# Two transformer blocks with windowed attention, convolution, feed-forward layers and RMS normalisation

A Trainium2 kernel in raw Bass, and a series of changes to it. Each change is traced through the code, then its result is given.

`Plan` builds one ordered list of jobs, and five engine programs walk that list, each issuing its own part of every job. Weights stream through `UNITS_HELD` = 3 slots and are split into high and low parts. Dense results use the PSUM banks in `dense_bank`, scores use `score_bank`, transposes alternate between the two banks of `turn_bank`, and value products and norms use `value_bank`; a ring of `Z_RING` = 5 SBUF buffers carries intermediates. Cross-engine order comes only from semaphores, many of whose expected counts `Signal.will` assigns in list order. At the end VectorE spreads the inverse root over a diagonal, TensorE multiplies it into `score_bank[0]`, VectorE scales the eight tiles of `x`, and SP stores them.

## The inputs

The reference program's inputs, by name, type and shape:

~~~text
x: float32 [1, 512, 1024]
norm_mix: float32 [1, 1024]
w_in: float32 [1, 1024, 4352]
b_gate: float32 [1, 2048]
sink: float32 [1, 8]
rpb: float32 [1, 8, 15, 31]
w_proj_a: float32 [1, 512, 1024]
w_proj_b: float32 [1, 512, 1024]
w_out: float32 [1, 1024, 1024]
norm_mlp: float32 [1, 1024]
w_up: float32 [1, 1024, 4096]
w_down: float32 [1, 4096, 1024]
norm_final: float32 [1024]
ffn1_norm_2: float32 [2, 1024]
ffn1_wg_2: float32 [2, 1024, 2816]
ffn1_wu_2: float32 [2, 1024, 2816]
ffn1_wd_2: float32 [2, 2816, 1024]
mix_norm_2: float32 [2, 1024]
w_in_2: float32 [2, 1024, 2304]
conv_w_2: float32 [2, 3, 512]
attn_sink_2: float32 [2, 8]
w_out_2: float32 [2, 1024, 1024]
ffn2_norm_2: float32 [2, 1024]
ffn2_wg_2: float32 [2, 1024, 2816]
ffn2_wu_2: float32 [2, 1024, 2816]
ffn2_wd_2: float32 [2, 2816, 1024]
final_norm_2: float32 [1024]
~~~

## The kernel

This version passes the check below. Parts that the changes do not touch are left out, as marked.

~~~python
from contextlib import ExitStack
from dataclasses import dataclass
import numpy as np
from concourse import mybir
F32 = mybir.dt.float32
F32R = mybir.dt.float32r
ALU = mybir.AluOpType
ACT = mybir.ActivationFunctionType
AX_X = mybir.AxisListType.X
P = 128
TOKENS = 512
D_MODEL = 1024
HEAD = 64
HEADS = 8
KV_HEADS = 2
GROUP = HEADS // KV_HEADS
BLOCK = 128
BLOCKS = TOKENS // BLOCK
KT = D_MODEL // P
FF_CHUNK = 8
FF_RING = FF_CHUNK + 2
FF1_TILES = 4096 // P
FF2_TILES = 2816 // P
LAYERS_2 = 2
EPS = 1e-6
SCALE = HEAD ** -0.5
MASKED = 1e30
UNIT = KT * P
UNITS_HELD = 3
Z_RING = 5
WARMING = 11
GRID_W = 64
GRID_R = TOKENS // GRID_W
WIN_W = 16
BLOCK_C = BLOCK // GRID_R
SPAN_C = 2 * BLOCK_C
REL_C = 31
REL_PAD = (BLOCK_C - 1 + SPAN_C) * GRID_R
REL_ROWS = GRID_R * HEADS
FINAL = 8
HALF_BLOCK = BLOCK // 2
WINDOW_1 = [(max(0, i - 1) * BLOCK, (min(BLOCKS, i + 2) - max(0, i - 1)) * BLOCK) for i in range(BLOCKS)]
WINDOW_2 = [(max(0, i - 1) * BLOCK, (i + 1 - max(0, i - 1)) * BLOCK) for i in range(BLOCKS)]
WINDOW_B = [(0, BLOCK + HALF_BLOCK)] + [(i * BLOCK - HALF_BLOCK, 2 * BLOCK) for i in (1, 2)] + \
           [((BLOCKS - 1) * BLOCK - HALF_BLOCK, BLOCK + HALF_BLOCK)]
CHUNKS_V = [(j * BLOCK, BLOCK) for j in range(BLOCKS)]
CHUNKS_VB = [(0, HALF_BLOCK)] + [(j * BLOCK - HALF_BLOCK, BLOCK) for j in range(1, BLOCKS)] + \
            [(TOKENS - HALF_BLOCK, HALF_BLOCK)]
def whole_chunks(windows):
    return [[(s // BLOCK + c, c * BLOCK, BLOCK) for c in range(n // BLOCK)] for s, n in windows]
KEYS = {"a": WINDOW_1, "b": WINDOW_B, "c0": WINDOW_2, "c1": WINDOW_2}
CHUNKS = {"a": whole_chunks(WINDOW_1), "c0": whole_chunks(WINDOW_2), "c1": whole_chunks(WINDOW_2),
          "b": [[(i, 0, CHUNKS_VB[i][1]), (i + 1, CHUNKS_VB[i][1], CHUNKS_VB[i + 1][1])] for i in range(BLOCKS)]}
SINK = {"a": 0, "b": None, "c0": 1, "c1": 2}
BUFFERS = {"a": 1, "b": 1, "c0": 2, "c1": 2}
MIX_NORM = {"a": 0, "c0": 3, "c1": 6}
GAIN = {0: 0, 1: 1, 3: 4, 4: 5, 5: 6, 6: 7, 7: 8}
class Signal:
    def __init__(self, handle, step=1):
        self.s, self.step, self.value, self.at = handle, step, 0, {}
    def will(self, key):
        assert key not in self.at, key
        self.value += self.step
        self.at[key] = self.value
    def __getitem__(self, key):
        return self.at[key]
class Once:
    def __init__(self, engine):
        self.e, self.had = engine, {}
    def wait_ge(self, semaphore, value):
        if value > self.had.get(semaphore.name, 0):
            self.had[semaphore.name] = value
            self.e.wait_ge(semaphore, value)
# ... lines 74 to 82 left out
class Plan:
    SIGNALS = {
# ... lines 85 to 92 left out
        "project": ("project_hi",), "project_lo": ("project_lo",),
        "gate": ("gated",), "merge_a": (), "merge_b": ("merged", "mg_hi", "mg_lo"), "residual": (),
        "relu": ("positive_squared", "act_hi", "act_lo"), "silu": ("silued",), "product": ("product", "act_hi", "act_lo"),
        "conv_c": (), "conv_h": ("conv_u",), "conv_own": ("conv_own",), "conv_earlier": ("conv_back_1", "conv_back_2"),
        "conv_b": ("conv_out",), "conv_hi": ("project_hi",), "conv_lo": ("project_lo",), "pad_conv": ("conv_padded",),
        "score": ("scored", "biased"), "mask_bias": ("bias_half", "bias_masked"), "softmax": ("sink_shift",),
        "exps": ("exped",), "turn": ("turned", "turn_copied"), "multiply": ("multiplied",),
        "normalise": ("row_total", "row_inv", "normalised"), "turn_out": ("turned", "y_hi"), "y_lo": ("y_lo",),
        "neg_sinks": ("neg_sinks",), "rel_bias": ("rel_spread",), "far_1": (), "far_2": (),
        "warm_root": (), "output": ("norm_summed", "rooted", "inverted"),
    }
    OF_SINKS = ("sink_shift", "row_total")
    def __init__(self, signals, units):
        self.sig, self.units, self.jobs = signals, units, []
        self.results, self.z_uses, self.banks = [], [], {}
        self.split_job, self.lo_by, self.unit_result = "split_v", {}, {}
        self.hidden, self.hidden_until = {}, []
        self.turns, self.values, self.scores, self.groups, self.chunks = [], [], [], {}, {}
        self.slot, self.beside = 0, []
        self.current, self.ready_results, self.pending_norm = 0, [], None
        self.h_last, self.x_result, self.phase_result = {}, {}, {}
    def add(self, job, key=(), r=None, z=None):
        self.jobs.append((job, key, r, z))
        for name in self.SIGNALS[job]:
            if name not in self.OF_SINKS or SINK[key[0]] is not None:
                self.sig[name].will(key)
        if r is not None and job not in ("k_step", "k_last"):
            self.sig["evacuated"].will(r)
    def value(self, name, key):
        return self.sig[name].s, self.sig[name].at[key]
    def later(self, slots, job, *key):
        self.beside.append((self.slot + slots, job, key))
        self.beside.sort(key=lambda step: step[0])
    def next_slot(self):
        while self.beside and self.beside[0][0] <= self.slot:
            self.run(*self.beside.pop(0)[1:])
        self.slot += 1
    def finish_beside(self):
        while self.beside:
            self.run(*self.beside.pop(0)[1:])
# ... lines 133 to 162 left out
    def z(self, name, key):
        self.z_uses.append((name, key))
        return len(self.z_uses) - 1
    def z_free(self, j):
        name, key = self.z_uses[j - Z_RING]
        return self.value(name, key)
    def split(self, u):
        self.lo_by[u] = f"w_added{u % UNITS_HELD}" if self.split_job == "split_g" else "w_lo_v"
        self.add(self.split_job, u)
        if self.split_job == "split_g":
            self.sig[self.lo_by[u]].will(u)
    def next_unit(self, r, slots=1):
        u = self.current
        self.unit_result[u] = r
        self.current += 1
        if u + UNITS_HELD < len(self.units):
            self.add("fetch", u + UNITS_HELD)
            self.later(slots, "split", u + UNITS_HELD)
    def result(self, unit, k_tiles, columns, source, bank=None):
        r = len(self.results)
        if bank is None:
            bank = (r if r < UNITS_HELD else r - 1) % 3
        self.results.append(Result(unit, k_tiles, columns, source, bank, self.banks.get(bank)))
        self.banks[bank] = r
        return r
    def steps(self, r, ks, slots=True):
        for k in ks:
            last = k == self.results[r].k_tiles - 1
            self.add("k_last" if last else "k_step", k, r)
            if last:
                self.sig["mm_done"].will(r)
            elif slots:
                self.next_slot()
    def dense(self, k_tiles, columns, source, closes_unit=True, bank=None, slots=1):
        r = self.result(self.current, k_tiles, columns, source, bank)
        self.steps(r, range(k_tiles))
        if closes_unit:
            self.next_unit(r, slots)
        self.next_slot()
        return r
    def dense_pair(self, k_tiles, source):
        pair = [self.result(self.current + n, k_tiles, 0, source) for n in range(2)]
        for r in pair:
            self.steps(r, range(k_tiles - 1))
        for r in pair:
            self.steps(r, [k_tiles - 1])
            self.next_unit(r, 0)
            self.next_slot()
        return pair
    def dense_h(self, s):
        if self.ready_results:
            return self.ready_results.pop(0)
        r = self.dense(KT, 0, ("h", s), slots=4 if s in MIX_NORM.values() else 1)
        self.h_last[s] = r
        if self.pending_norm is not None:
            self.norm(self.pending_norm)
            self.pending_norm = None
        return r
    def dense_first(self):
        results = [self.result(u, KT, 0, ("h", 0)) for u in range(UNITS_HELD)]
        for k in range(KT):
            self.add("h_tile", (0, k))
# ... lines 225 to 228 left out
            for r in results:
                self.steps(r, [k], slots=False)
        for r in results:
            self.steps(r, range(KT // 2, KT), slots=False)
            if r == results[-1]:
                self.norm(0)
            self.next_unit(r)
            self.next_slot()
            self.next_slot()
        self.ready_results = [*results, self.dense(KT, 0, ("h", 0), bank=3, slots=4)]
        self.h_last[0] = self.ready_results[-1]
    def norm(self, s):
        if s != 2:
            self.values.append(("rooted", s))
            self.add("norm", s, None, self.z("rms_inv", s))
            return
        self.values.append(("first_rooted", ()))
        self.turns.append(("norm_twice", s))
        self.add("norm_twice", s, None, (self.z("rooted", s), self.z("rms_inv", s)))
        self.later(12, "norm_first")
        for m in range(KT):
            self.later(16 + 4 * m, "rescale", m)
    def square(self, s, m):
        if m == 0:
            self.add("square_first", (s, m))
        else:
            self.add("square" if s > 0 else "square_zero", (s, m), None, self.z("square_sum", (s, m)))
    def norm_tile(self, s, m):
        self.add("h_tile", (s, m))
        self.square(s, m)
        if s == 2:
            if m == 0:
                self.add("scaled_first", (s, m))
            else:
                self.add("scaled", (s, m), None, self.z("scaled_sum", (s, m)))
    def output_norm_tile(self, m):
        if m < KT - 1:
            self.square(FINAL, m)
        else:
            self.add("square_last", (FINAL, m), None, self.z("norm_summed", FINAL))
        if m == KT - 2:
            self.add("warm_root")
    def stack(self, s, what):
        r = self.dense_h(s)
        self.add("stack", (s, what), r, self.z("stacked_lo", (s, what)))
        self.later(2, "stack_lo", s, what)
    def project_v(self, s, t, first):
        r = self.dense_h(s)
        starts = range(0, len(CHUNKS_V if t is None else CHUNKS_VB), 4)
        self.add("v_evac", (s, t), r, self.z("turned", (s, t, starts[-1])))
        for n, c in enumerate(starts):
            self.later(first + 2 * n, "v_turn", s, t, c)
    def project(self, s, what, t):
        r = self.dense_h(s)
        self.add("project", (what, t), r, self.z("project_lo", (what, t)))
        self.later(4 if what == "kb" else 2, "project_lo", what, t)
    def qkv_gqa(self, s, after_v):
        self.stack(s, "k")
        self.project_v(s, None, after_v)
        for t in range(4):
            self.stack(s, t)
    def attend(self, name, first, period, delay):
        for i in range(BLOCKS):
            chunks = range(len(CHUNKS[name][i]))
            for g in range(2):
                at = first + period * (2 * i + g)
                for n in range(GROUP):
                    self.later(at + n, "score", name, i, g, n)
                for c in chunks:
                    self.later(at + delay + 2 * c, "turn", name, i, g, c)
                for c in chunks:
                    self.later(at + delay + 3 + 2 * c, "multiply", name, i, g, c)
            self.later(at + delay + 2 * len(chunks) + 5, "turn_out", name, i)
    def out_projection(self, source, s):
        for m in range(KT):
            self.residual(m, self.dense(KT, 0, source))
            self.norm_tile(s, m)
    def residual(self, m, r):
        self.add("residual", m, r)
        self.results[r].x_before = self.x_result.get(m)
        self.x_result[m] = r
# ... lines 310 to 342 left out
                self.add("merge_b", m, r, self.z("mg_lo", m))
        self.out_projection(("mg",), 1)
        self.pending_norm = 1
    def second_mixer(self, layer):
        s, name = 3 + 3 * layer, f"c{layer}"
        self.phase_result[s] = len(self.results) - 1
        self.add("far_2", layer)
        self.add("pad_conv", layer)
        self.pending_norm = s
        self.qkv_gqa(s, 9)
        self.split_job = "split_g"
        self.attend(name, 5, 10, 11)
        for f in range(4):
            key = (layer, f)
            self.add("conv_c", key, self.dense_h(s))
            r = self.dense_h(s)
            self.add("conv_h", key, r, self.z("conv_u", key))
            self.later(3, "conv_own", *key)
            self.later(5, "conv_earlier", *key)
# ... lines 362 to 400 left out
    def hidden_free(self, key):
        s, t = key
        place = self.hidden[key]
        return self.phase_result[s] if t < FF_RING else self.hidden_until[place - FF_RING]
# ... lines 405 to 417 left out
def half(n):
    return slice(HEAD * n, HEAD * n + HEAD)
def block(i):
    return slice(i * BLOCK, (i + 1) * BLOCK)
def by_column(ap):
    return ap.rearrange("p (r c) -> p c r", r=GRID_R)
def column_major(ap):
    return ap.rearrange("p (c r) -> p c r", r=GRID_R)
def place(name, h):
    return h if name == "b" else 2 * (h % GROUP) + h // GROUP
def value_head(name, h):
    return h if name == "b" else h // GROUP
def two_blocks(nc, dram, out):
    stack = ExitStack()
    with stack:
        def sbuf(name, shape, dt=F32, on=stack):
            return on.enter_context(nc.sbuf_tensor(name, shape, dt))
        def signal(name, step=1):
            return Signal(stack.enter_context(nc.semaphore(name)), step)
# ... lines 437 to 500 left out
            cv_lo = sbuf("cv_lo", [P, 4, TOKENS], F32R, on)
            conv_c = sbuf("conv_c", [P, TOKENS], F32, on)
            conv_y = sbuf("conv_y", [P, TOKENS], F32, on)
            conv_u = sbuf("conv_u", [P, TOKENS + 2], F32, on)
            far_2 = sbuf("far_2", [P, HEADS, 2 * BLOCK], F32, on)
        far_1 = x[:, 0:6, :].rearrange("p a b -> p (a b)").rearrange("p (h n) -> p h n", h=HEADS)
        bank = [stack.enter_context(nc.psum_tensor(f"bank{i}", [P, TOKENS], F32)) for i in range(8)]
        dense_bank, score_bank, turn_bank, value_bank = bank[0:4], bank[3:5], bank[5:7], bank[7]
        names = dict.fromkeys(name for of in Plan.SIGNALS.values() for name in of)
        signals = {name: signal(name) for name in [*names, "mm_done", "evacuated", "ones_set", "eps_set", "rel_cleared", "spread", "rms_spread", "output_done"]}
        landed = [signal(f"w_landed{i}", 16) for i in range(UNITS_HELD)]
        first_landed = [signal(f"first_landed{q}", 16) for q in range(KT)]
        x_landed = [signal(f"x_landed{m}", 16) for m in range(KT)]
        x_back = [signal(f"x_back{m}", 16) for m in range(KT)]
        in_landed = {name: signal(f"{name}_landed", 16) for name in
                     ("gains", "identity", "far_1", "sinks", "gate_bias", "conv_w", "far_2", "rel", "bias")}
        signals["rel_kept"] = signal("rel_kept", 16)
        for i in range(UNITS_HELD):
            signals[f"w_added{i}"] = signal(f"w_added{i}", 16)
# ... lines 520 to 534 left out
        name_of = {0: "a", 3: "c0", 6: "c1"}
        def operand(source, k):
            if source[0] == "h":
                return h_hi[:, k, :], h_lo[:, k, :], ("h_lo", (source[1], k))
# ... lines 539 to 550 left out
        def product_pairs(name, h):
            if name == "b":
                return [(qb[:, h, :], kb_hi[:, h, :]), (qb[:, h, :], kb_lo[:, h, :])]
            kv = h // GROUP
            return [(queries[name][:, h, :], keys_hi[name][:, kv, :]), (queries[name][:, h, :], keys_lo[name][:, kv, :])]
        def scores_need(name, h):
            return ("project_lo", ("qb", h // 2)) if name == "b" else ("stacked_lo", (MIX_NORM[name], h % GROUP))
        def values_need(name):
            return ("v_copied", (0, 3, 4)) if name == "b" else ("v_copied", (MIX_NORM[name], None, 0))
# ... lines 560 to 564 left out
        def turn_freed(n):
            job, key = plan.turns[n]
            if job == "norm_twice":
                return done("mean_mixed", key)
            return done({"v_turn": "v_copied", "turn": "turn_copied", "turn_out": "y_lo"}[job], key)
        def score_free(n):
            if n < 2:
                return done("evacuated", UNITS_HELD)
            return done("biased", plan.scores[n - 2])
        def stats(t, i, g):
            return t[:, i % 2, 4 * g:4 * g + 4]
        def by_place(t, name, i, g):
            first, step = place(name, 4 * g), place(name, 4 * g + 1) - place(name, 4 * g)
            return t[:, i % 2, first:first + 3 * step + 1:step]
        def x_is(s, m):
            if s == 0:
                return x_landed[m].s, 16
            return done("evacuated", x_of[s, m])
# ... lines 583 to 588 left out
        def stack_copies(s, what):
            name = name_of[s]
            q, k_hi, k_lo = queries[name], keys_hi[name], keys_lo[name]
            if what == "k":
                return ([(kv, k_hi[half(to), kv, :]) for kv in range(KV_HEADS) for to in range(2)],
                        [(kv, k_hi[half(kv), kv, :], k_lo[half(to), kv, :]) for kv in range(KV_HEADS) for to in range(2)])
            tile = [q[:, what, :], q[:, GROUP + what, :]]
            return ([(n, tile[n][half(n), :]) for n in range(2)],
                    [(n, tile[n][half(n), :], tile[n][half(1 - n), :]) for n in range(2)])
        def project_copies(key):
            what, t = key
            if what == "qb":
                return ([(n, qb[half(n), 2 * t + n, :]) for n in range(2)],
                        [(n, qb[half(n), 2 * t + n, :], qb[half(1 - n), 2 * t + n, :]) for n in range(2)])
            return ([(n, kb_hi[half(to), 2 * t + n, :]) for n in range(2) for to in range(2)],
                    [(n, kb_hi[half(n), 2 * t + n, :], kb_lo[half(to), 2 * t + n, :]) for n in range(2) for to in range(2)])
        def first_part(q):
            return slice(P * q, P * q + P)
        def gate_buffer(n):
            if n < KT:
                return (square_sum, gates_a)[n % 2][:, :]
            return gates_b[:, n % 2, :]
        def h_gain(s, m):
            return gain_product[:, m:m + 1] if s == 2 else gains[:, GAIN[s], m:m + 1]
        def tensor_program(engine):
# ... lines 614 to 617 left out
            for job, key, r, zs in jobs:
# ... lines 619 to 675 left out
                elif job == "turn_out":
                    name, i = key
                    at = turn_at[job, key]
                    pe.wait_ge(*done("normalised", key))
                    pe.wait_ge(*turn_freed(at - 2))
                    for t in range(4):
                        turn = engine.transpose(turn_bank[at % 2][:, t * P:(t + 1) * P], out_q_of[BUFFERS[name]][:, t * P:(t + 1) * P], identity[:, :])
                    turn.then_inc(signals["turned"].s, 1)
                elif job == "v_turn":
                    s, t, c0 = key
                    part = (CHUNKS_V if t is None else CHUNKS_VB)[c0:c0 + 4]
                    at = turn_at[job, key]
                    pe.wait_ge(*done("evacuated", v_result[s, t]))
                    pe.wait_ge(in_landed["identity"].s, 16)
                    if at >= 2:
                        pe.wait_ge(*turn_freed(at - 2))
                    for n, (start, rows) in enumerate(part):
                        turn = engine.transpose(turn_bank[at % 2][0:rows, n * P:(n + 1) * P], z[v_buffer[s, t] % Z_RING][:, start:start + rows], identity[:, :])
                    turn.then_inc(signals["turned"].s, 1)
                elif job in ("norm", "norm_twice"):
                    s = key
                    pe.wait_ge(signals["ones_set"].s, 1)
                    at = value_at[("rooted", s) if job == "norm" else ("first_rooted", ())]
                    if at > 0:
                        pe.wait_ge(*done(*plan.values[at - 1]))
                    pe.wait_ge(*done("square_sum", (s, KT - 1)))
                    engine.matmul(value_bank[:, :], ones[:, :], square_sum[:, :], start=True, stop=True).then_inc(signals["norm_summed"].s, 1)
                    if job == "norm_twice":
                        at = turn_at[job, s]
                        pe.wait_ge(*turn_freed(at - 2))
                        pe.wait_ge(*done("scaled_sum", (s, KT - 1)))
                        engine.matmul(turn_bank[at % 2][:, :], ones[:, :], scaled_sum[:, :], start=True, stop=True).then_inc(signals["scaled_summed"].s, 1)
                elif job == "output":
                    pe.wait_ge(*done(*plan.values[-1]))
                    pe.wait_ge(*done("square_sum", (FINAL, KT - 2)))
                    for b in range(BLOCKS):
                        engine.matmul(value_bank[:, b:b + 1], square_sum[:, block(b)], ones[:, 0:1], start=b == 0, stop=False, skip_group_check=True)
                    pe.wait_ge(*done("squared", (FINAL, KT - 1)))
                    for b in range(BLOCKS):
                        summed = engine.matmul(value_bank[:, b:b + 1], z[zs[0] % Z_RING][:, block(b)], ones[:, 0:1], start=False, stop=True, skip_group_check=True)
                    summed.then_inc(signals["norm_summed"].s, 1)
                    pe.wait_ge(*done("biased", plan.scores[-1]))
                    for b in range(BLOCKS):
                        pe.wait_ge(signals["spread"].s, b + 1)
                        engine.matmul(score_bank[0][:, block(b)], ones[:, :], z[zs[1] % Z_RING][:, block(b)],
                                      start=b == 0, stop=True, skip_group_check=True).then_inc(signals["rms_spread"].s, 1)
        v_result, v_buffer = {}, {}
        for job, key, r, zs in jobs:
            if job == "v_evac":
                v_result[key], v_buffer[key] = r, zs
        def scalar_program(engine):
            act = Once(engine)
            act.wait_ge(signals["eps_set"].s, 1)
            engine.activation(root_ready[:, :], eps_col[:, :], ACT.Copy)
            def buffer(j):
                if j >= Z_RING:
                    act.wait_ge(*plan.z_free(j))
                return z[j % Z_RING][:, :]
            def square(key, to, m, event, scale=1.0):
                act.wait_ge(*x_is(*key))
                engine.activation(to, x[:, m, :], ACT.Square, scale=scale).then_inc(event.s, 1)
            for job, key, r, zs in jobs:
                if job == "split_first":
                    act.wait_ge(first_landed[key].s, 16)
                    engine.activation(all_hi[:, :, first_part(key)], all_raw[:, :, first_part(key)], ACT.Copy).then_inc(signals["first_hi"].s, 1)
                elif job in ("split_v", "split_g"):
                    u = key
                    s, width = u % UNITS_HELD, units[u][1]
                    act.wait_ge(landed[s].s, 16 * (u // UNITS_HELD))
                    act.wait_ge(*done("mm_done", plan.unit_result[u - UNITS_HELD]))
                    engine.activation(w_hi[s][:, 0:width], w_raw[s][:, 0:width], ACT.Copy).then_inc(signals["w_hi"].s, 1)
                    if job == "split_g":
                        act.wait_ge(*done("w_hi", u))
                        engine.activation(w_lo[s][:, 0:width], w_hi[s][:, 0:width].bitcast(F32), ACT.Copy, scale=-1.0).then_inc(signals["w_minus"].s, 1)
                elif job == "h_tile":
                    s, m = key
                    act.wait_ge(*x_is(s, m))
                    act.wait_ge(in_landed["gains"].s, 16)
                    if s > 0:
                        act.wait_ge(*done("mm_done", h_until[s]))
                    if s == 2:
                        act.wait_ge(*done("gain_product", ()))
                    engine.activation(h_hi[:, m, :], x[:, m, :], ACT.Copy, scale=h_gain(s, m)).then_inc(signals["h_hi"].s, 1)
                elif job == "square_first":
                    s, m = key
                    if s > 0:
                        act.wait_ge(*done("norm_summed", s - 1))
                    square(key, square_sum[:, :], m, signals["squared"])
                elif job in ("square", "square_zero", "square_last"):
# ... lines 765 to 831 left out
                elif job == "relu":
# ... lines 833 to 838 left out
                    act.wait_ge(*done("mm_done", plan.hidden_free(key)))
                    engine.activation(act_hi[:, place_, :], squared, ACT.Copy).then_inc(signals["act_hi"].s, 1)
                elif job == "silu":
                    act.wait_ge(*done("evacuated", r))
                    act.wait_ge(*plan.z_free(zs[1]))
                    engine.activation(z[zs[1] % Z_RING][:, :], z[zs[0] % Z_RING][:, :], ACT.Silu).then_inc(signals["silued"].s, 1)
                elif job == "product":
                    act.wait_ge(*done("product", key))
                    act.wait_ge(*done("mm_done", plan.hidden_free(key)))
                    engine.activation(act_hi[:, plan.hidden[key] % FF_RING, :], z[zs[1] % Z_RING][:, :], ACT.Copy).then_inc(signals["act_hi"].s, 1)
                elif job == "exps":
                    name, i, g = key
# ... lines 851 to 863 left out
                elif job == "turn":
# ... lines 865 to 867 left out
                    if n >= 2:
                        act.wait_ge(*done("multiplied", plan.chunks[BUFFERS[name]][n - 2]))
                    engine.activation(turned_of[BUFFERS[name]][0:rows, n % 2, :], turn_bank[at % 2][0:rows, :], ACT.Copy).then_inc(signals["turn_copied"].s, 1)
                elif job == "turn_out":
                    name, i = key
                    act.wait_ge(*done("turned", key))
                    engine.activation(y_hi_of[name][:, :, block(i)], turn_bank[turn_at[job, key] % 2][:, :].rearrange("p (t n) -> p t n", t=4),
                                      ACT.Copy).then_inc(signals["y_hi"].s, 1)
                elif job == "warm_root":
                    act.wait_ge(signals["eps_set"].s, 1)
                    engine.activation(root_ready[:, :], eps_col[:, :], ACT.Sqrt)
                elif job == "output":
                    act.wait_ge(*done("norm_summed", FINAL))
                    engine.activation(token_root[:, :], value_bank[:, 0:BLOCKS], ACT.Sqrt, bias=eps_col[:, :], scale=1 / D_MODEL).then_inc(signals["rooted"].s, 1)
        h_until, conv_buffer, merge_result = {}, {}, {}
        for s in range(1, FINAL):
            h_until[s] = plan.h_last[s - 1]
        for job, key, r, zs in jobs:
            if job == "conv_b":
                conv_buffer[key] = zs
            elif job == "merge_a":
                merge_result[key] = r
            elif job == "merge_b":
                merge_result[KT + key] = r
        def stats_before(name, i):
            if i >= 2:
                return name, i - 2
            return {"a": None, "b": ("a", i + 2), "c0": ("b", i + 2), "c1": ("c0", i + 2)}[name]
        def vector_program(engine):
            v = Once(engine)
            engine.memset(ones[:, :], 1.0).then_inc(signals["ones_set"].s, 1)
            engine.memset(eps_col[:, :], EPS).then_inc(signals["eps_set"].s, 1)
            def scale_out(r, to, s, view=None):
                src, scale = dense_bank[plan.results[r].bank][:, :], rms_inv[:, :]
                if view is not None:
                    src, scale, to = view(src), view(scale), column_major(to)
                v.wait_ge(*done("rms_inv", s))
                v.wait_ge(*done("mm_done", r))
                engine.tensor_tensor(to, src, scale, ALU.mult).then_inc(signals["evacuated"].s, 1)
            def buffer(j):
                if j >= Z_RING:
                    v.wait_ge(*plan.z_free(j))
                return z[j % Z_RING][:, :]
            def rest(lo, value, hi, event):
                engine.tensor_tensor(lo, value, hi.bitcast(F32), ALU.subtract).then_inc(signals[event].s, 1)
            for job, key, r, zs in jobs:
# ... lines 914 to 1070 left out
                elif job == "normalise":
# ... lines 1072 to 1080 left out
                    if out_before(name, i):
                        v.wait_ge(*done("turned", out_before(name, i)))
                    v.wait_ge(*done("multiplied", (name, i, 1, len(CHUNKS[name][i]) - 1)))
                    heads = lambda ap: ap.rearrange("p (h d) -> p h d", d=HEAD)
                    engine.tensor_tensor(heads(to[:, :]), heads(value_bank[:, :]), inverse.unsqueeze(2).broadcast_to([P, HEADS, HEAD]),
                                         ALU.mult).then_inc(signals["normalised"].s, 1)
                elif job == "y_lo":
                    name, i = key
# ... lines 1089 to 1091 left out
                elif job == "output":
                    v.wait_ge(*done("rooted", FINAL))
                    engine.reciprocal(token_inv[:, :], token_root[:, :]).then_inc(signals["inverted"].s, 1)
                    spread = buffer(zs[1])
                    v.wait_ge(in_landed["identity"].s, 16)
                    v.wait_ge(*done("inverted", FINAL))
                    for b in range(BLOCKS):
                        engine.tensor_scalar(spread[:, block(b)], identity[:, :], token_inv[:, b:b + 1], None, ALU.mult).then_inc(signals["spread"].s, 1)
                    v.wait_ge(signals["rms_spread"].s, BLOCKS)
                    for m in range(KT):
                        v.wait_ge(*x_is(FINAL, m))
                        engine.scalar_tensor_tensor(x[:, m, :], x[:, m, :], gains[:, 9, m:m + 1], score_bank[0][:, :],
                                                    ALU.mult, ALU.mult).then_inc(signals["output_done"].s, 1)
        stack_buffer, project_buffer, first_rescaled = {}, {}, None
        for job, key, r, zs in jobs:
            if job == "stack":
                stack_buffer[key] = zs
            elif job == "project":
                project_buffer[key] = zs
            elif job == "rescale":
                first_rescaled = max(q for q, result in enumerate(plan.results) if result.source[:2] == ("act", 1))
        def factor(r):
            return 0.5 if plan.results[r].source[0] == "act" and plan.results[r].source[1] > 1 else 1.0
        def out_before(name, i):
            if i > 0:
                return name, i - 1
            return {"a": None, "b": ("a", BLOCKS - 1), "c0": None, "c1": ("c0", BLOCKS - 1)}[name]
        def gpsimd_program(engine):
            pool = Once(engine)
            for job, key, r, zs in jobs:
                if job == "split_g":
                    s, width = key % UNITS_HELD, units[key][1]
                    pool.wait_ge(*done("w_minus", key))
                    engine.dma_start(w_lo[s][:, 0:width].bitcast(F32), w_raw[s][:, 0:width], accum_op=ALU.add).then_inc(signals[f"w_added{s}"].s, 16)
                elif job in ("square", "scaled"):
                    scaled = job == "scaled"
                    to = (scaled_sum if scaled else square_sum)[:, :]
                    name = "scaled_squared" if scaled else "squared"
                    pool.wait_ge(*done(name, key))
                    if key[1] > 1:
                        pool.wait_ge(*done("scaled_sum" if scaled else "square_sum", (key[0], key[1] - 1)))
                    engine.tensor_tensor(to, to, z[zs % Z_RING][:, :], ALU.add).then_inc(signals["scaled_sum" if scaled else "square_sum"].s, 1)
                elif job == "rel_bias":
                    rel_in, rel_out = (z[j % Z_RING] for j in zs)
                    for j in zs:
                        pool.wait_ge(*plan.z_free(j))
                    for i in range(GRID_R):
                        engine.dma_start(rel_in[i * HEADS:(i + 1) * HEADS, 0:GRID_R * REL_C].rearrange("h (a b) -> h a b", a=GRID_R),
                                         dram["rpb"][:, GRID_R - 1 - i:2 * GRID_R - 1 - i, :]).then_inc(in_landed["rel"].s, 16)
                    engine.memset(rel_out[0:REL_ROWS, 0:REL_PAD], 0.0).then_inc(signals["rel_cleared"].s, 1)
                    pad = GRID_R * GRID_R
                    pool.wait_ge(in_landed["rel"].s, 16 * GRID_R)
                    pool.wait_ge(signals["rel_cleared"].s, 1)
                    engine.tensor_scalar(rel_out[0:REL_ROWS, pad:pad + REL_C * GRID_R].rearrange("p (d r) -> p d r", r=GRID_R),
                                         rel_in[0:REL_ROWS, 0:GRID_R * REL_C].rearrange("p (r d) -> p d r", r=GRID_R),
                                         1 / SCALE, 0.0, ALU.mult, ALU.add).then_inc(signals["rel_spread"].s, 1)
                    pool.wait_ge(*done("rel_kept", ()))
                    for c in range(BLOCK_C):
                        off = (BLOCK_C - 1 - c) * GRID_R
                        engine.dma_start(rel_bias[c * GRID_R:(c + 1) * GRID_R, :, :],
                                         dram["rel_scratch"].rearrange("(r h) x -> r h x", h=HEADS)[:, :, off:off + 2 * BLOCK]).then_inc(in_landed["bias"].s, 16)
                elif job == "mask_bias":
# ... lines 1154 to 1156 left out
                    heads = lambda t, a, b: t[:, 4 * g:4 * g + 4, :].rearrange("p h (j r) -> p h j r", r=GRID_R)[:, :, a:b, :]
                    pool.wait_ge(in_landed["bias"].s, 16 * BLOCK_C)
                    if i == 0:
                        pool.wait_ge(*done("multiplied", ("a", BLOCKS - 1, 1, len(CHUNKS["a"][BLOCKS - 1]) - 1)))
                    else:
                        pool.wait_ge(*done("biased", ("b", i - 1, g, GROUP - 1)))
                    for (a, b), sign, base, event in ((lower, 1, GRID_R - 1, "bias_half"), (upper, -1, (WIN_W - 1) * GRID_R, "bias_masked")):
                        in_place = i == 1 and sign < 0
                        if sign < 0:
                            pool.wait_ge(*done("bias_half", key))
                        engine.affine_select(out=heads(masked_bias, a - first, b - first),
                                             in_=heads(masked_bias, a, b) if in_place else heads(rel_bias, a, b),
                                             compare_op=ALU.is_ge, fill=-MASKED, base=base + sign * GRID_R * a,
                                             pattern=[[0, 4], [sign * GRID_R, b - a], [0, GRID_R]], channel_multiplier=-sign).then_inc(signals[event].s, 1)
                elif job == "merge_b":
                    m = key
                    pool.wait_ge(*done("merged", m))
                    engine.dma_start(x[:, m, :], dram["x"][m * P:(m + 1) * P, :]).then_inc(x_back[m].s, 16)
                elif job == "conv_h":
                    layer, f = key
                    pool.wait_ge(*done("evacuated", r))
                    if f > 0:
                        pool.wait_ge(*done("conv_back_2", (layer, f - 1)))
                    engine.tensor_tensor(conv_u[:, 2:TOKENS + 2], z[zs % Z_RING][:, :], conv_c[:, :], ALU.mult).then_inc(signals["conv_u"].s, 1)
                elif job == "conv_b":
                    pool.wait_ge(*done("evacuated", r))
                    pool.wait_ge(*done("conv_back_2", key))
                    engine.tensor_tensor(z[zs % Z_RING][:, :], z[zs % Z_RING][:, :], conv_y[:, :], ALU.mult).then_inc(signals["conv_out"].s, 1)
        def sync_program(engine):
            sp = Once(engine)
            def fetch(u):
                s, (src, width) = u % UNITS_HELD, units[u]
                if u < 2 * UNITS_HELD:
                    sp.wait_ge(*done("first_lo", KT - 1))
                else:
                    sp.wait_ge(*done(plan.lo_by[u - UNITS_HELD], u - UNITS_HELD))
                engine.dma_start(w_raw[s][:, 0:width], src).then_inc(landed[s].s, 16)
            engine.dma_start(gains[:, :, :], dram["gains"]).then_inc(in_landed["gains"].s, 16)
            for m in range(KT):
                engine.dma_start(x[:, m, :], dram["x"][m * P:(m + 1) * P, :]).then_inc(x_landed[m].s, 16)
# ... lines 1197 to 1201 left out
            for job, key, r, zs in jobs:
                if job == "fetch":
                    fetch(key)
                elif job == "rel_bias":
                    sp.wait_ge(*done("rel_spread", ()))
                    engine.dma_start(dram["rel_scratch"], z[zs[1] % Z_RING][0:REL_ROWS, 0:REL_PAD]).then_inc(signals["rel_kept"].s, 16)
                elif job == "far_1":
                    sp.wait_ge(*done("h_lo", (0, KT - 1)))
                    sp.wait_ge(*done("squared", (0, KT - 1)))
                    engine.dma_start(far_1, dram["far_1"]).then_inc(in_landed["far_1"].s, 16)
                elif job == "far_2":
                    sp.wait_ge(*done("mm_done", plan.phase_result[3 + 3 * key]))
                    engine.dma_start(far_2[:, :, :], dram["far_2"]).then_inc(in_landed["far_2"].s, 16)
                elif job == "output":
                    for m in range(KT):
                        sp.wait_ge(signals["output_done"].s, m + 1)
                        engine.dma_start(out[m * P:(m + 1) * P, :], x[:, m, :]).then_inc(out_stored.s, 16)
            engine.wait_ge(out_stored.s, 16 * KT)
        programs = stack.enter_context(nc.Block())
        programs.tensor(tensor_program)
        programs.vector(vector_program)
        programs.scalar(scalar_program)
        programs.gpsimd(gpsimd_program)
        programs.sync(sync_program)
def plan_units(dram):
    units = []
    def column_tiles(w, tiles):
        units.extend((w[t].rearrange("p k n -> p (k n)"), w.shape[2] * w.shape[3]) for t in tiles)
    def down(w, chunk, size):
        for m in range(KT):
            src = w[m, :, chunk * FF_CHUNK:chunk * FF_CHUNK + size, :].rearrange("p k n -> p (k n)")
            units.append((src, size * P))
# ... lines 1234 to 1259 left out
def tiled(w, width=P, columns=None, rows=None):
    if rows is not None:
        w = w[rows]
    if columns is not None:
        w = w[:, columns]
    k, n = w.shape
    return np.ascontiguousarray(w.reshape(k // P, P, n // width, width).transpose(2, 1, 0, 3))
def head_order():
    return np.concatenate([np.arange(HEAD) + HEAD * h for m in range(GROUP) for h in (m, m + GROUP)])
def distances():
    query = np.arange(BLOCK)[:, None]
    both = np.abs(query + BLOCK - np.arange(3 * BLOCK)[None, :])
    past = query + BLOCK - np.arange(2 * BLOCK)[None, :]
    slopes = 2.0 ** -(np.arange(HEADS) + 1.0)[None, :, None] / SCALE
    return ((-slopes * np.where(both <= BLOCK, both, MASKED)[:, None, :]).astype(np.float32),
            (-slopes * np.where((past >= 0) & (past < BLOCK), past, MASKED)[:, None, :]).astype(np.float32))
def kernel(**inputs):
# ... lines 1277 to 1323 left out
    dram = {name: nc.dram_tensor(f"{name}_dram", v.shape, mybir.dt.from_np(v.dtype), kind="ExternalInput").ap()
            for name, v in arrays.items()}
    dram["rel_scratch"] = nc.dram_tensor("rel_scratch_dram", (GRID_R * HEADS, REL_PAD), F32, kind="Internal").ap()
    out = nc.dram_tensor("out_dram", (D_MODEL, TOKENS), F32, kind="ExternalOutput").ap()
# ... lines 1328 to 1331 left out
~~~

## The check

Each version is built for the chip and then run in the instruction-level simulator with its race detector on. The run must end, and the outputs must be finite and agree with the reference within bounds. A version can fail by a data race (a PSUM bank conflict among them), a semaphore race, a deadlock, NaN or inf, wrong values, a read of memory that it has not written, or a refusal by the build. The simulator fills memory that was never written with NaN and refuses most reads of bytes that still belong to an earlier tile.

## Change 1, to the kernel above

~~~diff
--- before.py
+++ after.py
@@ -29,6 +29,7 @@
 UNITS_HELD = 3
 Z_RING = 5
 WARMING = 11
+BY_POOL = 2
 GRID_W = 64
 GRID_R = TOKENS // GRID_W
 WIN_W = 16
@@ -99,7 +100,7 @@
         "exps": ("exped",), "turn": ("turned", "turn_copied"), "multiply": ("multiplied",),
         "normalise": ("row_total", "row_inv", "normalised"), "turn_out": ("turned", "y_hi"), "y_lo": ("y_lo",),
         "neg_sinks": ("neg_sinks",), "rel_bias": ("rel_spread",), "far_1": (), "far_2": (),
-        "warm_root": (), "output": ("norm_summed", "rooted", "inverted"),
+        "warm_root": (), "output": ("norm_summed", "rooted", "inverted", "root_copied"),
     }
     OF_SINKS = ("sink_shift", "row_total")
     def __init__(self, signals, units):
@@ -193,11 +194,11 @@
                 self.sig["mm_done"].will(r)
             elif slots:
                 self.next_slot()
-    def dense(self, k_tiles, columns, source, closes_unit=True, bank=None, slots=1):
+    def dense(self, k_tiles, columns, source, closes_unit=True, bank=None):
         r = self.result(self.current, k_tiles, columns, source, bank)
         self.steps(r, range(k_tiles))
         if closes_unit:
-            self.next_unit(r, slots)
+            self.next_unit(r)
         self.next_slot()
         return r
     def dense_pair(self, k_tiles, source):
@@ -212,7 +213,7 @@
     def dense_h(self, s):
         if self.ready_results:
             return self.ready_results.pop(0)
-        r = self.dense(KT, 0, ("h", s), slots=4 if s in MIX_NORM.values() else 1)
+        r = self.dense(KT, 0, ("h", s))
         self.h_last[s] = r
         if self.pending_norm is not None:
             self.norm(self.pending_norm)
@@ -235,7 +236,7 @@
             self.next_unit(r)
             self.next_slot()
             self.next_slot()
-        self.ready_results = [*results, self.dense(KT, 0, ("h", 0), bank=3, slots=4)]
+        self.ready_results = [*results, self.dense(KT, 0, ("h", 0), bank=3)]
         self.h_last[0] = self.ready_results[-1]
     def norm(self, s):
         if s != 2:
@@ -281,7 +282,7 @@
     def project(self, s, what, t):
         r = self.dense_h(s)
         self.add("project", (what, t), r, self.z("project_lo", (what, t)))
-        self.later(4 if what == "kb" else 2, "project_lo", what, t)
+        self.later(2, "project_lo", what, t)
     def qkv_gqa(self, s, after_v):
         self.stack(s, "k")
         self.project_v(s, None, after_v)
@@ -349,7 +350,7 @@
         self.add("far_2", layer)
         self.add("pad_conv", layer)
         self.pending_norm = s
-        self.qkv_gqa(s, 9)
+        self.qkv_gqa(s, 12)
         self.split_job = "split_g"
         self.attend(name, 5, 10, 11)
         for f in range(4):
@@ -507,7 +508,7 @@
         bank = [stack.enter_context(nc.psum_tensor(f"bank{i}", [P, TOKENS], F32)) for i in range(8)]
         dense_bank, score_bank, turn_bank, value_bank = bank[0:4], bank[3:5], bank[5:7], bank[7]
         names = dict.fromkeys(name for of in Plan.SIGNALS.values() for name in of)
-        signals = {name: signal(name) for name in [*names, "mm_done", "evacuated", "ones_set", "eps_set", "rel_cleared", "spread", "rms_spread", "output_done"]}
+        signals = {name: signal(name) for name in [*names, "mm_done", "evacuated", "ones_set", "eps_set", "rel_cleared", "spread", "rms_spread", "gained", "output_done", "output_done_g"]}
         landed = [signal(f"w_landed{i}", 16) for i in range(UNITS_HELD)]
         first_landed = [signal(f"first_landed{q}", 16) for q in range(KT)]
         x_landed = [signal(f"x_landed{m}", 16) for m in range(KT)]
@@ -879,6 +880,10 @@
                 elif job == "output":
                     act.wait_ge(*done("norm_summed", FINAL))
                     engine.activation(token_root[:, :], value_bank[:, 0:BLOCKS], ACT.Sqrt, bias=eps_col[:, :], scale=1 / D_MODEL).then_inc(signals["rooted"].s, 1)
+                    for m in range(BY_POOL):
+                        engine.activation(x[:, m, :], x[:, m, :], ACT.Copy, scale=gains[:, 9, m:m + 1]).then_inc(signals["gained"].s, 1)
+                    act.wait_ge(signals["rms_spread"].s, BLOCKS)
+                    engine.activation(rms_inv[:, :], score_bank[0][:, :], ACT.Copy).then_inc(signals["root_copied"].s, 1)
         h_until, conv_buffer, merge_result = {}, {}, {}
         for s in range(1, FINAL):
             h_until[s] = plan.h_last[s - 1]
@@ -1098,7 +1103,7 @@
                     for b in range(BLOCKS):
                         engine.tensor_scalar(spread[:, block(b)], identity[:, :], token_inv[:, b:b + 1], None, ALU.mult).then_inc(signals["spread"].s, 1)
                     v.wait_ge(signals["rms_spread"].s, BLOCKS)
-                    for m in range(KT):
+                    for m in range(BY_POOL, KT):
                         v.wait_ge(*x_is(FINAL, m))
                         engine.scalar_tensor_tensor(x[:, m, :], x[:, m, :], gains[:, 9, m:m + 1], score_bank[0][:, :],
                                                     ALU.mult, ALU.mult).then_inc(signals["output_done"].s, 1)
@@ -1168,6 +1173,11 @@
                                              in_=heads(masked_bias, a, b) if in_place else heads(rel_bias, a, b),
                                              compare_op=ALU.is_ge, fill=-MASKED, base=base + sign * GRID_R * a,
                                              pattern=[[0, 4], [sign * GRID_R, b - a], [0, GRID_R]], channel_multiplier=-sign).then_inc(signals[event].s, 1)
+                elif job == "output":
+                    pool.wait_ge(*done("root_copied", FINAL))
+                    for m in range(BY_POOL):
+                        pool.wait_ge(signals["gained"].s, m + 1)
+                        engine.tensor_tensor(x[:, m, :], x[:, m, :], rms_inv[:, :], ALU.mult).then_inc(signals["output_done_g"].s, 1)
                 elif job == "merge_b":
                     m = key
                     pool.wait_ge(*done("merged", m))
@@ -1213,8 +1223,11 @@
                     sp.wait_ge(*done("mm_done", plan.phase_result[3 + 3 * key]))
                     engine.dma_start(far_2[:, :, :], dram["far_2"]).then_inc(in_landed["far_2"].s, 16)
                 elif job == "output":
-                    for m in range(KT):
-                        sp.wait_ge(signals["output_done"].s, m + 1)
+                    for m in (2, 3, 0, 4, 5, 1, 6, 7):
+                        if m < BY_POOL:
+                            sp.wait_ge(signals["output_done_g"].s, m + 1)
+                        else:
+                            sp.wait_ge(signals["output_done"].s, m - BY_POOL + 1)
                         engine.dma_start(out[m * P:(m + 1) * P, :], x[:, m, :]).then_inc(out_stored.s, 16)
             engine.wait_ge(out_stored.s, 16 * KT)
         programs = stack.enter_context(nc.Block())
~~~

The change hands the first `BY_POOL` output tiles to ScalarE and GpSimd through a copy of `score_bank[0]` in `rms_inv`, reorders the stores, and alters several slot delays. Two things are to be checked: whether ScalarE and VectorE are kept from accessing `score_bank[0]` at the same time, and whether every reader of `rms_inv` is finished before ScalarE overwrites it.

`rms_spread` is incremented four times, once by each matmul that writes a 128-column block of `score_bank[0]`, which is `bank[3]`. ScalarE runs `act.wait_ge(signals["rms_spread"].s, BLOCKS)` and then reads all 512 columns into `rms_inv`. VectorE runs `v.wait_ge(signals["rms_spread"].s, BLOCKS)` and reads the same columns in its first `scalar_tensor_tensor`. The same fourth increment releases both. VectorE's remaining wait, `x_is(FINAL, m)`, counts evacuations; it never waits for `root_copied`, and ScalarE never waits for `output_done`. The Trainium skill, page "PSUM — Partial Sum Buffer", forbids two engines in one bank and quadrant at once, two reads included, and both reads span all 128 partitions.

`rms_inv` is read by `scale_out` on VectorE. VectorE increments `spread` in its `output` job, behind those calls in a FIFO queue, and TensorE needs `spread` before `rms_spread`. The old readers are therefore finished before ScalarE writes, and GpSimd reads only after `root_copied`. That place holds, but the two reads of `bank[3]` stay unordered, which is a data race.

Verdict: it fails with a data race.

Result: the version failed with a data race.

~~~text
PsumBankConflict: PSUM bank conflict (core 0): DVE READ(bank3) and the earlier Activation READ(bank3) both use PSUM bank 3, partitions 0-31, and nothing orders them: the earlier instruction is Activation instruction #1240 and engine DVE is only synchronized with Activation instructions through #1237. Two engines may not access one 2048-byte PSUM bank within the same 32-partition quadrant at the same time, reads included and whether or not their bytes overlap (here partitions 0-127 on Activation and 0-127 on DVE): the bank is one single-ported RAM per partition and the hardware does not arbitrate. On trn2 the NEFF runs to completion and NRT reports TRAINIUM_NC_ERROR_TYPE_PSUM_COLLISION (NRT_EXEC_COMPLETED_WITH_ERR, code 1004), a colliding read can return corrupted data and a colliding Activation or DVE write is mostly dropped; measured for every pairing of a PE write, an Activation read or write and a DVE read or write in one block, clean across quadrants and across banks. Order the two with a semaphore wait, or put them on different banks. (neuron-cc's scheduler fences such pairs, in a pass concourse does not run; Tile serializes the accesses to each PSUM bank.)
[cut]
~~~

## Change 2, to the kernel above

~~~diff
--- before.py
+++ after.py
@@ -193,11 +193,11 @@
                 self.sig["mm_done"].will(r)
             elif slots:
                 self.next_slot()
-    def dense(self, k_tiles, columns, source, closes_unit=True, bank=None, slots=1):
+    def dense(self, k_tiles, columns, source, closes_unit=True, bank=None):
         r = self.result(self.current, k_tiles, columns, source, bank)
         self.steps(r, range(k_tiles))
         if closes_unit:
-            self.next_unit(r, slots)
+            self.next_unit(r)
         self.next_slot()
         return r
     def dense_pair(self, k_tiles, source):
@@ -212,7 +212,7 @@
     def dense_h(self, s):
         if self.ready_results:
             return self.ready_results.pop(0)
-        r = self.dense(KT, 0, ("h", s), slots=4 if s in MIX_NORM.values() else 1)
+        r = self.dense(KT, 0, ("h", s))
         self.h_last[s] = r
         if self.pending_norm is not None:
             self.norm(self.pending_norm)
@@ -235,7 +235,7 @@
             self.next_unit(r)
             self.next_slot()
             self.next_slot()
-        self.ready_results = [*results, self.dense(KT, 0, ("h", 0), bank=3, slots=4)]
+        self.ready_results = [*results, self.dense(KT, 0, ("h", 0), bank=3)]
         self.h_last[0] = self.ready_results[-1]
     def norm(self, s):
         if s != 2:
@@ -281,7 +281,7 @@
     def project(self, s, what, t):
         r = self.dense_h(s)
         self.add("project", (what, t), r, self.z("project_lo", (what, t)))
-        self.later(4 if what == "kb" else 2, "project_lo", what, t)
+        self.later(2, "project_lo", what, t)
     def qkv_gqa(self, s, after_v):
         self.stack(s, "k")
         self.project_v(s, None, after_v)
~~~

The change drops the `slots` parameter of `dense`, so every weight split it queues comes after one slot, and queues every `project_lo` two slots after its `project`. Two things are to be checked: whether each `split` job, at its new place in the engine queues, waits only on events that can still come, and whether `project_lo` for `kb` still follows the events it needs without blocking the `z` ring.

`next_unit` records `self.unit_result[u] = r` and adds the `fetch` of unit `u + UNITS_HELD` before it calls `later`; by then `steps` has added `k_last` and called `will(r)` on `mm_done`. The split of that unit waits for `landed[s]`, which the fetch raises, and for `mm_done` of `r`. With one slot, the closing `next_slot` of `dense` advances past the current slot, and, unless `finish_beside` runs it first, the split enters `jobs` after the first `k_step` of the next result. Both producers are still ahead of it. Every engine walks `jobs` in the same order, so these waits point backwards and close no circle. The `mm_done` wait also still protects `w_hi[s]` from the earlier unit's matmuls.

`project` is added together with its `z` use, and `later(2, "project_lo", what, t)` can only place `project_lo` behind it, so `evacuated` and `project_hi` come first. Use `j` of the ring waits for the event of use `j - Z_RING`. Going from four slots to two for `kb` moves that releasing event forward in the list, never behind a wait for it. `will` assigns counts as jobs are added, so `project_lo` counts follow the new order.

Verdict: it passes the check.

Result: the version passed the check.

## Change 3, on top of change 2

~~~diff
--- before.py
+++ after.py
@@ -29,6 +29,7 @@
 UNITS_HELD = 3
 Z_RING = 5
 WARMING = 11
+BY_POOL = 2
 GRID_W = 64
 GRID_R = TOKENS // GRID_W
 WIN_W = 16
@@ -99,7 +100,7 @@
         "exps": ("exped",), "turn": ("turned", "turn_copied"), "multiply": ("multiplied",),
         "normalise": ("row_total", "row_inv", "normalised"), "turn_out": ("turned", "y_hi"), "y_lo": ("y_lo",),
         "neg_sinks": ("neg_sinks",), "rel_bias": ("rel_spread",), "far_1": (), "far_2": (),
-        "warm_root": (), "output": ("norm_summed", "rooted", "inverted"),
+        "warm_root": (), "output": ("norm_summed", "rooted", "inverted", "root_copied"),
     }
     OF_SINKS = ("sink_shift", "row_total")
     def __init__(self, signals, units):
@@ -349,7 +350,7 @@
         self.add("far_2", layer)
         self.add("pad_conv", layer)
         self.pending_norm = s
-        self.qkv_gqa(s, 9)
+        self.qkv_gqa(s, 12)
         self.split_job = "split_g"
         self.attend(name, 5, 10, 11)
         for f in range(4):
@@ -507,7 +508,7 @@
         bank = [stack.enter_context(nc.psum_tensor(f"bank{i}", [P, TOKENS], F32)) for i in range(8)]
         dense_bank, score_bank, turn_bank, value_bank = bank[0:4], bank[3:5], bank[5:7], bank[7]
         names = dict.fromkeys(name for of in Plan.SIGNALS.values() for name in of)
-        signals = {name: signal(name) for name in [*names, "mm_done", "evacuated", "ones_set", "eps_set", "rel_cleared", "spread", "rms_spread", "output_done"]}
+        signals = {name: signal(name) for name in [*names, "mm_done", "evacuated", "ones_set", "eps_set", "rel_cleared", "spread", "rms_spread", "rms_for_pool", "gained", "output_done", "output_done_g"]}
         landed = [signal(f"w_landed{i}", 16) for i in range(UNITS_HELD)]
         first_landed = [signal(f"first_landed{q}", 16) for q in range(KT)]
         x_landed = [signal(f"x_landed{m}", 16) for m in range(KT)]
@@ -719,6 +720,12 @@
                         pe.wait_ge(signals["spread"].s, b + 1)
                         engine.matmul(score_bank[0][:, block(b)], ones[:, :], z[zs[1] % Z_RING][:, block(b)],
                                       start=b == 0, stop=True, skip_group_check=True).then_inc(signals["rms_spread"].s, 1)
+                    pe.wait_ge(*turn_freed(len(plan.turns) - 1))
+                    pe.wait_ge(*turn_freed(len(plan.turns) - 2))
+                    for b in range(BLOCKS):
+                        spread = engine.matmul(turn_bank[0][:, block(b)], ones[:, :], z[zs[1] % Z_RING][:, block(b)],
+                                              start=b == 0, stop=True, skip_group_check=True)
+                    spread.then_inc(signals["rms_for_pool"].s, 1)
         v_result, v_buffer = {}, {}
         for job, key, r, zs in jobs:
             if job == "v_evac":
@@ -879,6 +886,10 @@
                 elif job == "output":
                     act.wait_ge(*done("norm_summed", FINAL))
                     engine.activation(token_root[:, :], value_bank[:, 0:BLOCKS], ACT.Sqrt, bias=eps_col[:, :], scale=1 / D_MODEL).then_inc(signals["rooted"].s, 1)
+                    for m in range(BY_POOL):
+                        engine.activation(x[:, m, :], x[:, m, :], ACT.Copy, scale=gains[:, 9, m:m + 1]).then_inc(signals["gained"].s, 1)
+                    act.wait_ge(signals["rms_for_pool"].s, 1)
+                    engine.activation(rms_inv[:, :], turn_bank[0][:, :], ACT.Copy).then_inc(signals["root_copied"].s, 1)
         h_until, conv_buffer, merge_result = {}, {}, {}
         for s in range(1, FINAL):
             h_until[s] = plan.h_last[s - 1]
@@ -1098,7 +1109,7 @@
                     for b in range(BLOCKS):
                         engine.tensor_scalar(spread[:, block(b)], identity[:, :], token_inv[:, b:b + 1], None, ALU.mult).then_inc(signals["spread"].s, 1)
                     v.wait_ge(signals["rms_spread"].s, BLOCKS)
-                    for m in range(KT):
+                    for m in range(BY_POOL, KT):
                         v.wait_ge(*x_is(FINAL, m))
                         engine.scalar_tensor_tensor(x[:, m, :], x[:, m, :], gains[:, 9, m:m + 1], score_bank[0][:, :],
                                                     ALU.mult, ALU.mult).then_inc(signals["output_done"].s, 1)
@@ -1168,6 +1179,11 @@
                                              in_=heads(masked_bias, a, b) if in_place else heads(rel_bias, a, b),
                                              compare_op=ALU.is_ge, fill=-MASKED, base=base + sign * GRID_R * a,
                                              pattern=[[0, 4], [sign * GRID_R, b - a], [0, GRID_R]], channel_multiplier=-sign).then_inc(signals[event].s, 1)
+                elif job == "output":
+                    pool.wait_ge(*done("root_copied", FINAL))
+                    for m in range(BY_POOL):
+                        pool.wait_ge(signals["gained"].s, m + 1)
+                        engine.tensor_tensor(x[:, m, :], x[:, m, :], rms_inv[:, :], ALU.mult).then_inc(signals["output_done_g"].s, 1)
                 elif job == "merge_b":
                     m = key
                     pool.wait_ge(*done("merged", m))
@@ -1213,8 +1229,11 @@
                     sp.wait_ge(*done("mm_done", plan.phase_result[3 + 3 * key]))
                     engine.dma_start(far_2[:, :, :], dram["far_2"]).then_inc(in_landed["far_2"].s, 16)
                 elif job == "output":
-                    for m in range(KT):
-                        sp.wait_ge(signals["output_done"].s, m + 1)
+                    for m in (2, 3, 0, 4, 5, 1, 6, 7):
+                        if m < BY_POOL:
+                            sp.wait_ge(signals["output_done_g"].s, m + 1)
+                        else:
+                            sp.wait_ge(signals["output_done"].s, m - BY_POOL + 1)
                         engine.dma_start(out[m * P:(m + 1) * P, :], x[:, m, :]).then_inc(out_stored.s, 16)
             engine.wait_ge(out_stored.s, 16 * KT)
         programs = stack.enter_context(nc.Block())
~~~

The change spreads the final factor into `turn_bank[0]` as well, has ScalarE copy it to `rms_inv` for GpSimd to finish `BY_POOL` tiles, reorders the stores and delays one `v_turn` in each second mixer. Two things are to be checked: whether all earlier accesses to `turn_bank[0]` are complete before the added matmuls write it, and whether the last readers of `rms_inv` are finished before ScalarE overwrites it.

Turn `n` uses `turn_bank[n % 2]`, and the printed users wait for `turn_freed(at - 2)` before writing. The added waits name `len(plan.turns) - 1` and `len(plan.turns) - 2`, neighbouring indices of which one is even, so the last reader of `turn_bank[0]` is covered. Four matmuls then fill 4 × 128 columns. Per the Trainium skill, page "PSUM — Partial Sum Buffer", `start=b == 0` clears the bank's bits so the other three overwrite, and matmuls complete in program order, so the increment on the last vouches for all. ScalarE reads `bank[5]` while VectorE reads `bank[3]`.

`rms_inv` is read by `scale_out` on VectorE. TensorE passes `spread` = 4 first, and VectorE raises `spread` behind its `scale_out` calls in a FIFO queue, so `rms_for_pool` follows those reads. GpSimd then waits for `root_copied` and for `gained` at 1 and 2. Stores await `output_done` 1 to 6 against six increments and `output_done_g` 1 and 2 against two. At 12 slots `v_turn` still falls within the 32 slots of the four later stacks, ahead of `attend`.

Verdict: it passes the check.

Result: the version passed the check.

## Change 4, on top of change 3

~~~diff
--- before.py
+++ after.py
@@ -1179,11 +1179,6 @@
                                              in_=heads(masked_bias, a, b) if in_place else heads(rel_bias, a, b),
                                              compare_op=ALU.is_ge, fill=-MASKED, base=base + sign * GRID_R * a,
                                              pattern=[[0, 4], [sign * GRID_R, b - a], [0, GRID_R]], channel_multiplier=-sign).then_inc(signals[event].s, 1)
-                elif job == "output":
-                    pool.wait_ge(*done("root_copied", FINAL))
-                    for m in range(BY_POOL):
-                        pool.wait_ge(signals["gained"].s, m + 1)
-                        engine.tensor_tensor(x[:, m, :], x[:, m, :], rms_inv[:, :], ALU.mult).then_inc(signals["output_done_g"].s, 1)
                 elif job == "merge_b":
                     m = key
                     pool.wait_ge(*done("merged", m))
@@ -1229,11 +1224,8 @@
                     sp.wait_ge(*done("mm_done", plan.phase_result[3 + 3 * key]))
                     engine.dma_start(far_2[:, :, :], dram["far_2"]).then_inc(in_landed["far_2"].s, 16)
                 elif job == "output":
-                    for m in (2, 3, 0, 4, 5, 1, 6, 7):
-                        if m < BY_POOL:
-                            sp.wait_ge(signals["output_done_g"].s, m + 1)
-                        else:
-                            sp.wait_ge(signals["output_done"].s, m - BY_POOL + 1)
+                    for m in range(KT):
+                        sp.wait_ge(signals["output_done"].s, m + 1)
                         engine.dma_start(out[m * P:(m + 1) * P, :], x[:, m, :]).then_inc(out_stored.s, 16)
             engine.wait_ge(out_stored.s, 16 * KT)
         programs = stack.enter_context(nc.Block())
~~~

The change removes the `output` job from `gpsimd_program` and has `sync_program` store all `KT` tiles in order, each after a count of `output_done`. Two things are to be checked: whether `output_done` reaches every count up to `KT` that `sync_program` awaits, and whether a count of `m + 1` means that tile `m` of `x` holds its final value.

VectorE increments `output_done` inside `for m in range(BY_POOL, KT)`, so the count ends at 6. SP now awaits `m + 1` for `m` from 0 to 7. The first six waits can be met; those for 7 and 8 cannot, so SP would park at the store of tile 6. That fault lies late in the loop.

The first increment of `output_done` follows VectorE's work on tile 2, and it releases SP's store of tile 0. Tile 0 is written by ScalarE, in `engine.activation(x[:, m, :], x[:, m, :], ACT.Copy, scale=gains[:, 9, m:m + 1])`, issued after the `ACT.Sqrt` that raises `rooted`. The chain behind `output_done` is `rooted`, `inverted`, `spread`, `rms_spread`, so it covers ScalarE only through the square root. The later write raises `gained`, which no engine awaits any more.

SP's read of tile 0 of `x` is thus unordered against ScalarE's write of it. This happens at the first store, before the count can run out. Tiles 0 and 1 also never receive the factor in `rms_inv`, so they would be wrong even if ordered. The version has a data race on `x`.

Verdict: it fails with a data race.

Result: the version failed with a data race.

~~~text
RaceCondition: Single-core race (core 0)
READ(x) without proper synchronization with prior op WRITE(x) which is Activation instruction #1238, but this READ is only synchronized with Activation instructions through #1237. The current op is SDMA packets on HWDGE queue of SP (qSPDynamicHW) engines 0,1,2,3,4,5,6,7,8,9,10,11,12,13,14,15 (#460 on engine 0).
Prior Instruction I-19010 : ACT Activation out=[dt.float32@x_set:[[4096, 128], [1, 512]]] in=[dt.float32@x_set:[[4096, 128], [1, 512]], 0, dt.float32@gains_set+72:[[80, 128], [1, 1]], 0] func=ActivationFunctionType.Copy  update:S[gained]++1
[cut]
~~~
